# A change to a kernel

A Trainium2 kernel in raw Bass. Each change is traced through the code before it is run; then its result is given, and at the end why.

## The inputs

From the reference program:

~~~python
D_MODEL = 1024
BATCH = 1
SEQ = 512
DEPTH = 1
DEC_BATCH = 8
DEC_SEQ = 4
PAST_LEN = 4096
PAGE_SIZE = 128
N_META = 16
MIX_WIDTH = D_MODEL
GDN_WIDTH = MIX_WIDTH // 2
CONF_WIDTH = MIX_WIDTH - GDN_WIDTH
GDN_HEAD_DIM = 128
GDN_HEADS = GDN_WIDTH // GDN_HEAD_DIM
GDN_CONV = 4
GDN_CHUNK = 64
QKV_WIDTH = 3 * GDN_WIDTH
CONF_CONV = 31
IN_WIDTH = QKV_WIDTH + GDN_WIDTH + 2 * GDN_HEADS + 2 * CONF_WIDTH
N_KEYS = 128
N_EXPERTS = N_KEYS * N_KEYS
PEER_HEADS = 8
PEER_KEY_DIM = 128
PEER_TOPK = 16
PEER_BLOCK = 128
DT_MIN = 0.001
DT_MAX = 0.1
EPS = 1e-6
kernel_name = 'gdn_conformer_peer_hybrid_step'
_drawn_inputs = setup_inputs
def setup_inputs(seed: int = 0) -> dict:
    key = jax.random.key(seed)
    ks = jax.random.split(key, 24)
    f32 = jnp.float32
    def nrm(k, shape, scale):
        return scale * jax.random.normal(k, shape, f32)
    dt = jnp.exp(jax.random.uniform(ks[7], (DEPTH, GDN_HEADS), f32, math.log(DT_MIN), math.log(DT_MAX)))
    return {
        'x_prompt': nrm(ks[0], (BATCH, SEQ, D_MODEL), 1.0),
        'x_sample': nrm(ks[1], (DEC_BATCH, DEC_SEQ, D_MODEL), 1.0),
        'state_gdn': nrm(ks[2], (DEPTH, DEC_BATCH, GDN_HEADS, GDN_HEAD_DIM, GDN_HEAD_DIM), 0.05),
        'state_qkv_conv': nrm(ks[3], (DEPTH, DEC_BATCH, GDN_CONV - 1, QKV_WIDTH), 1.0),
        'state_conf_conv': nrm(ks[4], (DEPTH, DEC_BATCH, CONF_CONV - 1, CONF_WIDTH), 1.0),
        'meta_tokens': nrm(ks[5], (N_META, D_MODEL), 1.0),
        'norm_mix_w': 1.0 + nrm(ks[6], (DEPTH, D_MODEL), 0.02),
        'w_in': nrm(ks[8], (DEPTH, D_MODEL, IN_WIDTH), D_MODEL ** -0.5),
        'conv_qkv_w': nrm(ks[9], (DEPTH, GDN_CONV, QKV_WIDTH), GDN_CONV ** -0.5),
        'a_log': jnp.log(jax.random.uniform(ks[10], (DEPTH, GDN_HEADS), f32, 1.0, 16.0)),
        'dt_bias': dt + jnp.log(-jnp.expm1(-dt)),
        'gdn_norm_w': 1.0 + nrm(ks[11], (DEPTH, GDN_HEAD_DIM), 0.02),
        'conf_dw_w': nrm(ks[12], (DEPTH, CONF_CONV, CONF_WIDTH), CONF_CONV ** -0.5),
        'conf_dw_b': nrm(ks[13], (DEPTH, CONF_WIDTH), 0.02),
        'conf_ln_w': 1.0 + nrm(ks[14], (DEPTH, CONF_WIDTH), 0.02),
        'conf_ln_b': nrm(ks[15], (DEPTH, CONF_WIDTH), 0.02),
        'w_out': nrm(ks[16], (DEPTH, MIX_WIDTH, D_MODEL), MIX_WIDTH ** -0.5),
        'norm_ffn_w': 1.0 + nrm(ks[17], (DEPTH, D_MODEL), 0.02),
        'w_query': nrm(ks[18], (DEPTH, D_MODEL, PEER_HEADS * 2 * PEER_KEY_DIM), D_MODEL ** -0.5),
        'sub_keys': nrm(ks[19], (DEPTH, PEER_HEADS, 2, N_KEYS, PEER_KEY_DIM), PEER_KEY_DIM ** -0.5),
        'expert_u': nrm(ks[20], (DEPTH, N_EXPERTS, D_MODEL), D_MODEL ** -0.5),
        'expert_v': nrm(ks[21], (DEPTH, N_EXPERTS, D_MODEL), PEER_HEADS ** -0.5),
        'final_norm_w': 1.0 + nrm(ks[22], (D_MODEL,), 0.02),
    }
def setup_inputs(seed=0):
    import zlib
    import numpy as np
    out = dict(_drawn_inputs(seed))
    spreads = {}
    factors = {'gdn_norm_w': 36.311,
     'conf_ln_w': 29.482,
     'conf_ln_b': 30.477,
     'final_norm_w': 22.467,
     'norm_ffn_w': 16.386}
    for name, (base, spread) in spreads.items():
        noise = np.random.default_rng([zlib.crc32(name.encode()), seed]).standard_normal(out[name].shape)
        drawn = base * np.exp(spread * noise) if base else spread * noise
        out[name] = jnp.asarray(drawn.astype(out[name].dtype))
    for name, factor in factors.items():
        out[name] = (out[name] * factor).astype(out[name].dtype)
    return out
~~~

## The kernel

This version passes the check below. Parts that the changes do not touch are left out, as marked.

~~~python
from contextlib import ExitStack
import numpy as np
import concourse.bass as bass
from concourse import mybir
F32 = mybir.dt.float32
F32R = mybir.dt.float32r
U32 = mybir.dt.uint32
BF16 = mybir.dt.bfloat16
ALU = mybir.AluOpType
ACT = mybir.ActivationFunctionType
AX = mybir.AxisListType
P = 128
D = 1024
KT = D // P
META, SEQ, NSEQ, STEPS = 16, 512, 8, 4
TP = META + SEQ
TS = NSEQ * STEPS
NT = TP + TS
TB = 112
NTB = NT // TB
HALF = NT // 2
HEADS, DH = 4, 128
QC, CC = 4, 31
QKV, GW, CW = 1536, 512, 512
NQ, NG = QKV // P, CW // P
# ... lines 26 to 30 left out
PH, KD, NK, TOPK = 8, 128, 128, 16
NE = NK * NK
PAIRS = PH * TOPK
EPS = 1e-6
BIG = 1e30
LOWEST = -3.0e38
CHUNKS = [(0, 128), (128, 128), (256, 128), (384, 128), (512, 16), (TP, TS)]
SAMPLE = len(CHUNKS) - 1
# ... lines 39 to 41 left out
TSP = 128
TD = TPE - TSP
ND = 4
DB = TD // ND
NTP = 1 + ND
PT = [(0, TSP)] + [(TSP + DB * i, DB) for i in range(ND)]
LASTP = SEQ - TSP - (ND - 1) * DB
# ... lines 49 to 71 left out
class Steps:
    def __init__(self, sem, counts):
        self.sem, self.counts, self.n = sem, counts, 0
    def op(self, ins, *name):
        ins.then_inc(self.sem, 1)
        self.n += 1
        if name:
            self.counts[name] = self.n
        return ins
    def now(self, eng):
        if self.n:
            eng.wait_ge(self.sem, self.n)
    def wait(self, eng, *name):
        eng.wait_ge(self.sem, self.counts.get(name, 1))
# ... lines 86 to 97 left out
BLOCKS = linear_blocks()
# ... lines 99 to 102 left out
def build(nc, ins, outs, counts):
    (x_prompt, x_sample, state_gdn, state_qkv, state_conf, meta, norm_mix_w, w_in, conv_qkv_w, a_log,
     dt_bias, gdn_norm_w, conf_dw_w, conf_dw_b, conf_ln_w, conf_ln_b, w_out, norm_ffn_w, w_query,
     sub_keys, expert_uT, expert_u, expert_v, final_norm_w) = ins
    (y_prompt, y_sample, gdn_prompt, qkv_prompt, conf_prompt, gdn_sample, qkv_sample, conf_sample) = outs
# ... lines 108 to 114 left out
    with ctx:
        def at(name, shape, dt, word):
            return nc.alloc_sbuf_tensor_at(name, shape, dt, offset=base + 4 * word)
        base = -(-nc.sbuf_base // 64) * 64
        room = (nc.sbuf_top - base) // 4
        used = {"all": 0}
# ... lines 121 to 127 left out
        ident = place("ident", [P, P])
# ... lines 129 to 139 left out
        cols = place("cols", [P, 61])
        dwcols = place("dwcols", [P, CC * NG])
        w_wrow = used["all"]
        wrow = place("wrow", [P, D])
        w_xT = used["all"]
        xT = place("xT", [P, 2, KT, NT], F32R)
# ... lines 146 to 151 left out
        xn = place("xn", [P, 2, D], region="n")
        sq = place("sq", [P, D], region="n")
        ss = place("ss", [P, 3 * 8], region="n")
# ... lines 155 to 166 left out
        sqT = place("sqT", [P, NQ, NSEQ * (QC - 1)], region="m")
# ... lines 168 to 178 left out
        crow = place("crow", [61, P], region="c")
        dwrow = place("dwrow", [CC * NG, P], region="c")
        sconf = place("sconf", [120, 2, CW], region="c")
        sqkv = place("sqkv", [NSEQ * (QC - 1), QKV], region="c")
        scT = place("scT", [P, NG, NSEQ * (CC - 1)], region="c")
# ... lines 184 to 202 left out
        fs = place("fs", [P, 24], region="p")
# ... lines 204 to 233 left out
        lnst = at("lnst", [TB, NTB, 6 + 2 + 2], F32, late + 1088)
        sqb = [at(f"sqb{i}", [P, NT], F32, m0 + 512 + 1024 * i) for i in range(2)]
        RA2 = at("RA2", [P, 3 * CW], F32, raws)
        KTM = at("KTM", [TS, NSEQ * DH], F32, gdn0 + 512 * 3)
        ONB = [at(f"ONB{i}", [P, HEADS, DH], F32, raws + 3 * KT * WB + D + 512 * i) for i in range(2)]
        RA3 = at("RA3", [CC - 1 + TS, CW], F32, late + 1176 + 832)
        keysrow = at("keysrow", [P, 2 * PH, KD], F32, used["n"])
        wrs = raws - 4 * KT * WB
# ... lines 242 to 252 stand in the diff
        psum = ctx.enter_context(nc.psum_tensor("psum", [P, 8 * 512], F32))
        bank = [psum[:, 512 * i:512 * i + 512] for i in range(8)]
        xnP = psum[:, 1024:2048]
        def sem(name):
            return ctx.enter_context(nc.semaphore(name))
        V = Steps(sem("vector_done"), counts.setdefault("V", {}))
# ... lines 259 to 265 stand in the diff
        pair_in = [sem(f"pair_in{i}") for i in range(4)]
        u_high, u_low = sem("u_high"), sem("u_low")
        s_mm, gelu_done = sem("s_mm"), sem("gelu_done")
        act_out = [sem(f"act_out{i}") for i in range(2)]
        rowg_in = [sem(f"rowg_in{i}") for i in range(4)]
        dot_done, axpy_done = sem("dot_done"), sem("axpy_done")
        oh_ready, gate_mm, gate_bank = sem("oh_ready"), sem("gate_mm"), sem("gate_bank")
        gblk_out = [sem(f"gblk_out{i}") for i in range(2)]
        act_in = [sem(f"act_in{i}") for i in range(3)]
        g_in = [sem(f"g_in{i}") for i in range(2)]
        a_mul, a_high, a_low = sem("a_mul"), sem("a_high"), sem("a_low")
        v_high, v_low = sem("v_high"), sem("v_low")
        p_mm, y_bank = sem("p_mm"), sem("y_bank")
        hf_in = sem("hf_in")
        y_out = [sem(f"y_out{i}") for i in range(2)]
        out_done = sem("out_done")
        h2_done = sem("h2_done")
        ss_out = sem("ss_out")
        ss_in = [sem(f"ss_in{i}") for i in range(HEADS)]
        nb = len(BLOCKS)
        first = {k: next(b for b in range(nb) if BLOCKS[b][0] == k) for k in ("ab", "out", "query")}
# ... lines 287 to 356 left out
        def pair_landed(eng, n):
            m = n // 2
# ... lines 359 to 366 stand in the diff
            return range(by(e), by(e + 1))
        def unit_read(eng, u):
# ... lines 369 to 385 left out
        def conv_parts(dst, dstq, src, srcq, j):
            d3 = dstq.rearrange("p (q s) -> p q s", q=NSEQ)
            s3 = srcq.rearrange("p (q s) -> p q s", q=NSEQ)
            return (dst, src[:, j:j + TP]), (d3, s3[:, :, j:j + STEPS])
        block = ctx.enter_context(nc.Block())
# ... lines 391 to 405 stand in the diff
                             x_prompt[0, TSP:TSP + (ND - 1) * DB, :].rearrange("(t p) d -> p t d", p=DB)
                             ).then_inc(s, 16)
                sp.dma_start(dst[0:LASTP, ND, :], x_prompt[0, SEQ - LASTP:SEQ, :]).then_inc(s, 16)
# ... lines 409 to 415 stand in the diff
                             ).then_inc(out_done, 16)
                for hh in range(HEADS):
                    V.wait(sp, "low", first["out"] + hh // 2)
# ... lines 419 to 426 left out
                sp.dma_start(conf_prompt[0, 0], RA3[0:CC - 1, :]).then_inc(out_done, 16)
                sp.dma_start(conf_sample[0][:, CC - 1 - STEPS:, :], RA3[CC - 1:, :]).then_inc(out_done, 16)
                V.wait(sp, "su", SAMPLE - 1)
                sp.dma_start(gdn_prompt[0, 0].rearrange("h k v -> k h v"), state[:]).then_inc(out_done, 16)
                sp.wait_ge(out_done, 16 * 8)
            for b in range(nb):
                if b == first["out"] + 2:
                    mixer_io()
                    G.wait(sp, "cconv", 2)
# ... lines 436 to 444 stand in the diff
                        sp.dma_start(gdn_sample[0].rearrange("b h k v -> h k b v")[hh], SS[hh][:]
                                     ).then_inc(ss_out, 16)
                    sp.wait_ge(ss_out, 32 * (b - first["out"] - 3))
                if b >= 4:
                    V.wait(sp, "low", b - 4)
                at_ = 0
                for name, c0, n in BLOCKS[b][2]:
                    sp.dma_start(RAW[:, b % 4, :, at_:at_ + n], WEIGHTS[name][:, :, c0:c0 + n]
                                 ).then_inc(raw_in[b % 4], 16)
                    at_ += n
                if b == first["query"] + 5:
                    V.wait(sp, "h2", "last")
                    sp.dma_start(h2_dram[0], h[:, 0, :]).then_inc(h2_done, 16)
                    sp.dma_start(h2_dram[1:NTP, 0:DB, :].rearrange("t p d -> p t d"), h[0:DB, 1:NTP, :]
                                 ).then_inc(h2_done, 16)
            V.wait(sp, "xn", 2, NTP - 1)
            load_row(final_norm_w.rearrange("(a d) -> a d", a=1), row_in[2])
            Vw = expert_v[0].rearrange("(p k) d -> p k d", p=NK)
            def load_pair(m):
                slot = (m + 1) % 4
                if m < 4:
                    V.wait(sp, "low", nb - 1 - (nb - 1 - slot) % 4)
# ... lines 467 to 507 left out
            def store_y(t):
                V.wait(sp, "yo", t)
                if t == 0:
# ... lines 511 to 520 stand in the diff
                    load_g(e // 4 + 2)
                if e % 2 == 1:
# ... lines 523 to 526 left out
                if e == 16:
                    sp.wait_ge(s_mm, NK)
                    sp.dma_start(hf[:, 0, :], h2_dram[0]).then_inc(hf_in, 16)
                    sp.dma_start(hf[0:DB, 1:NTP, :], h2_dram[1:NTP, 0:DB, :].rearrange("t p d -> p t d")
                                 ).then_inc(hf_in, 16)
# ... lines 532 to 535 left out
            sp.wait_ge(y_out[0], 16 * 4)
            sp.wait_ge(y_out[1], 16 * 2)
        @block.gpsimd
        def _(pool):
            n = 0
            for dst, src in (
# ... lines 542 to 551 left out
                pool.dma_start(dst, src).then_inc(small_in, 16)
                n += 1
            assert n == 10
            def op(ins, *name):
                G.op(ins, *name)
                G.now(pool)
# ... lines 558 to 589 left out
            T.wait(pool, "xT", 1, NTB - 1, 1)
            V.wait(pool, "xn", 1, NTB - 1)
# ... lines 592 to 596 left out
            for c in (0, 2):
                if c == 2:
                    V.wait(pool, "low", first["out"] - 2)
# ... lines 600 to 621 left out
            for n in range(NK):
                pool.wait_ge(u_high, n + 1)
                pool.tensor_tensor(ws(n)[:, 1], raw(n), ws(n)[:, 0].bitcast(F32), ALU.subtract).then_inc(u_low, 1)
# ... lines 625 to 635 left out
                gather(expert_v[0], PAIRS + s_)
        @block.tensor
# ... lines 638 to 667 stand in the diff
                for u in range(UNIT0[b], UNIT0[b + 1]):
                    if u >= 4:
                        unit_read(pe, u - 4)
                    n = u - UNIT0[b]
                    for kt in range(KT):
                        for i, (pw, px) in enumerate(((0, 0), (0, 1), (1, 0))):
                            go = dict(start=(kt == 0 and i == 0), stop=(kt == KT - 1 and i == 2))
                            if kind == "out":
                                c0, c = PT[n]
                                last = mm(bank[u % 4][0:c, 0:WB], xT[:, px, kt, META + c0:META + c0 + c],
                                          W[:, pw, kt, :], **go)
                            else:
                                m, half = n // 2, n % 2
                                hw = PHALF if kind == "query" else HALF
# ... lines 682 to 687 stand in the diff
                    V.wait(pe, "scT")
                    for ci, (c0, c) in enumerate(CHUNKS):
                        last = pe.transpose(bank[4][0:c, 8 * ci:8 * ci + 8], abT[:, c0:c0 + c], ident[0:8, 0:8])
                    T.op(last, "ab")
                elif b == SC_CUM:
                    V.wait(pe, "g")
                    V.wait(pe, "gm")
                    for ci, (c0, c) in enumerate(CHUNKS):
# ... lines 696 to 698 left out
                        mm(bank[5][0:rows_, 8 * ci + 4:8 * ci + 8], (same_s if s_ else ones)[0:c, 0:rows_],
                           tok[0:c, GD, ci, :])
                    T.op(mm(bank[6][:, 0:TS], ones[0:TS, :], gm[:].rearrange("p b h -> p (b h)")), "cum")
                elif b >= SC_QK:
                    for c_ in (2 * (b - SC_QK), 2 * (b - SC_QK) + 1):
                        A.wait(pe, "qk2", c_)
                        for ci, (c0, c) in enumerate(CHUNKS):
# ... lines 706 to 712 stand in the diff
                scalars(b)
            A.wait(pe, "qtail")
# ... lines 715 to 718 left out
            for c in range(NQ):
                last = pe.transpose(bank[4 + c // 4][0:QC - 1 + TS, P * (c % 4):P * (c % 4) + P], qtail[:, c, :],
# ... lines 721 to 735 left out
            def tile(ci):
                c0, c = CHUNKS[ci]
# ... lines 738 to 838 left out
                else:
                    if ci:
                        V.wait(pe, "su", ci - 1)
# ... lines 842 to 880 left out
            def sample_state(hh):
                V.wait(pe, f"ktm{hh}", SAMPLE)
                for i in range(2):
                    if hh >= 2:
                        V.wait(pe, f"su{hh - 2}{i}", SAMPLE)
                    b_ = gbank(f"su{hh}{i}", SAMPLE)
                    for q in range(4):
                        last = mm(b_[:, P * q:P * q + P], KTM[0:TS, P * (4 * i + q):P * (4 * i + q) + P],
                                  SETS[0]["VN"][0:TS, hh, :])
                    T.op(last, f"su{hh}{i}", SAMPLE)
            V.wait(pe, "on", SAMPLE - 1)
# ... lines 892 to 916 stand in the diff
                T.op(last, "score", ct)
            for b in range(first["query"], nb):
                linear(b)
                i = b - first["query"]
# ... lines 921 to 955 left out
            for e in range(NK):
                pe.wait_ge(a_low, e + 1)
                pe.wait_ge(v_low, e + 1)
                for dt in ((4, 5, 6, 7, 2, 3, 0, 1) if e == 0 else range(KT)):
                    if e == 0:
# ... lines 961 to 964 left out
                        elif dt == 0:
                            pe.wait_ge(gelu_done, NK)
                    for i, (pw, pa) in enumerate(((0, 0), (0, 1), (1, 0))):
                        last = mm(bank[dt][:, 0:TD], ws(NK + e)[:, pw, dt * P:(dt + 1) * P], AR[:, e % 4, pa, :],
                                  start=(e == 0 and i == 0), stop=(e == NK - 1 and i == 2))
                    if e == NK - 1:
# ... lines 971 to 982 stand in the diff
            def fn(out, in_, f, *name, **kw):
                return A.op(act.activation(out, in_, f, **kw), *name)
            def high(b):
                n = sum(x[2] for x in BLOCKS[b][2])
                act.wait_ge(raw_in[b % 4], 16 * raw_count[b])
# ... lines 988 to 1011 stand in the diff
                kind, i, _ = BLOCKS[b]
                for u in range(UNIT0[b], UNIT0[b + 1]):
# ... lines 1014 to 1017 left out
                    cols_ = slice(half * HALF, (half + 1) * HALF)
# ... lines 1019 to 1028 left out
                    elif kind == "qkv":
# ... lines 1030 to 1035 left out
                        else:
# ... lines 1037 to 1040 left out
                            if c == 0:
                                V.wait(act, "sqT")
                            fn(x[:, :, 0:QC - 1], seqs(sqT[:, c, :]), ACT.Copy)
                            fn(qtail[:, c, :], bk[:, k - (QC - 1):HALF], ACT.Copy, "unit", u)
                    elif kind == "glu":
                        if n == 0 and i == 1:
                            V.wait(act, "xn", 1, NTB - 1)
                        if n == 0 and i >= 2:
                            V.wait(act, "low", first["out"] - 2)
# ... lines 1050 to 1052 left out
                        elif n == 1:
# ... lines 1054 to 1056 left out
                            if i == 0:
                                V.wait(act, "scT")
                            fn(x[:, :, 0:CC - 1], seqs(scT[:, i, :]), ACT.Copy)
                        else:
                            if n == 2 and b > GLUS[0]:
                                V.wait(act, "glu", BLOCKS[max(g for g in GLUS if g < b)][1])
                            fn(gate[:, cols_], src, ACT.Sigmoid, "unit", u)
# ... lines 1064 to 1072 stand in the diff
                    V.wait(act, "ab")
                    fn(tok[:, X2], tok[:, BETA], ACT.Exp, scale=-1.0)
                    fn(tok[:, X3], tok[:, GD], ACT.Abs)
                    A.now(act)
                    fn(tok[:, X3], tok[:, X3], ACT.Exp, scale=-1.0)
                    fn(dtb[:, HEADS:], dtb[:, HEADS:], ACT.Exp, "exps")
                elif b == SC_AB + 1:
# ... lines 1080 to 1107 left out
            V.wait(act, "low", first["out"] - 1)
            for i in range(3):
                fn(RA2[0:QC - 1 + TS, 512 * i:512 * i + 512], bank[4 + i][0:QC - 1 + TS, :], ACT.Copy, "tails")
            def tile(ci):
                c0, c = CHUNKS[ci]
# ... lines 1113 to 1158 left out
            def ln_tile(ci):
# ... lines 1160 to 1169 left out
                for c in range(NG):
                    fn(cT[:, c, t * TB:(t + 1) * TB], gbank("ln", ci)[:, c * TB:(c + 1) * TB], ACT.Silu, "ln", ci,
                       bias=cols[:, 56 + c:57 + c], scale=cols[:, 52 + c:53 + c])
            side_by_side(tile, ln_tile)
            V.wait(act, "delta")
            A.now(act)
# ... lines 1176 to 1190 stand in the diff
                    act.wait_ge(s_mm, n - 3)
                act.activation(ws(n)[:, 0], raw(n), ACT.Copy).then_inc(u_high, 1)
            def hi_v(e):
# ... lines 1194 to 1199 left out
                act.activation(ws(n)[:, 0], raw(n), ACT.Copy).then_inc(v_high, 1)
# ... lines 1201 to 1244 left out
            for e in range(NK):
# ... lines 1246 to 1250 left out
                act.activation(AR[:, e % 4, 0, :], act2[:, e // 2 % 3, e % 2, :], ACT.Copy).then_inc(a_high, 1)
# ... lines 1252 to 1254 left out
                if e == AX_END + 4:
                    V.wait(act, "hf", 0)
                    fn(yo[:, 1, :], hf[:, 0, :], ACT.Square, "ss", 3, 0, accum_out=fs[:, 0:1])
                if e == AX_END + 8:
                    V.wait(act, "ms", 3, 0)
                    fn(fs[:, 16:17], fs[:, 8:9], ACT.Sqrt, "rt", 3, 0)
            for dt in range(1, KT, 2):
# ... lines 1262 to 1270 stand in the diff
        def _(dve):
            def op(ins, *name):
                return V.op(ins, *name)
            def chain(ins, *name):
                V.op(ins, *name)
                V.now(dve)
            tt = dve.tensor_tensor
            def low(b):
                n = sum(x[2] for x in BLOCKS[b][2])
                A.wait(dve, "high", b)
                op(tt(WR[:, b % 2, 1, :, 0:n], RAW[:, b % 4, :, 0:n], WR[:, b % 2, 0, :, 0:n].bitcast(F32),
# ... lines 1282 to 1309 stand in the diff
                    T.wait(dve, "ab")
                    for ci, (c0, c) in enumerate(CHUNKS):
                        op(tt(tok[0:c, GD, ci, :], bank[4][0:c, 8 * ci:8 * ci + 4], dtb[0:c, 0:HEADS], ALU.add))
                        op(dve.tensor_copy(tok[0:c, BETA, ci, :], bank[4][0:c, 8 * ci + 4:8 * ci + 8]), "ab")
                elif b == SC_AB + 1:
                    A.wait(dve, "exps")
                    op(dve.tensor_scalar(tok[:, X2], tok[:, X2], 1.0, None, ALU.add))
# ... lines 1317 to 1335 left out
            def conformer_conv(c):
                if c == NG - 1:
                    T.wait(dve, "ab")
                for j in range(CC):
                    w = dwcols[:, NG * j + c:NG * j + c + 1]
                    V.now(dve)
                    for d, x in conv_parts(cT[:, c, 0:TP], cT[:, c, TP:], gext[c][:, 0:CEXT], gext[c][:, CEXT:], j):
                        if j == 0:
                            op(dve.tensor_scalar(d, x, w, cols[:, 48 + c:49 + c], ALU.mult, ALU.add))
                        else:
                            op(dve.scalar_tensor_tensor(d, x, w, d, ALU.mult, ALU.add))
# ... lines 1347 to 1352 stand in the diff
            T.wait(dve, "sqT")
            op(dve.tensor_copy(sqT[:].rearrange("p c n -> p (c n)"), bank[5][:, 0:24 * NQ]), "sqT")
            T.wait(dve, "scT")
# ... lines 1356 to 1364 stand in the diff
                if kind == "qkv":
                    for c in (2 * i, 2 * i + 1):
# ... lines 1367 to 1369 left out
                        for j in range(QC):
                            w = cols[:, NQ * j + c:NQ * j + c + 1]
# ... lines 1372 to 1413 left out
            def tile(ci):
                c0, c = CHUNKS[ci]
# ... lines 1416 to 1535 left out
            def sample_state(hh):
                if hh:
                    T.wait(dve, f"su{hh - 1}1", SAMPLE)
                op(tt(KTM[:].rearrange("p (b d) -> p b d", b=NSEQ),
                      SETS[0]["KE"][0:TS, hh, :].unsqueeze(1).to_broadcast([TS, NSEQ, DH]),
                      seq_of[:].unsqueeze(2).to_broadcast([TS, NSEQ, DH]), ALU.mult), f"ktm{hh}", SAMPLE)
                dve.wait_ge(ss_in[hh], 16)
                S_ = SS[hh]
                op(tt(S_[:], S_[:], gls[:, :, hh:hh + 1].to_broadcast([P, NSEQ, DH]), ALU.mult))
                yield
                V.now(dve)
                for i in range(2):
                    T.wait(dve, f"su{hh}{i}", SAMPLE)
                    op(tt(S_[:, 4 * i:4 * i + 4], S_[:, 4 * i:4 * i + 4],
                          gbank(f"su{hh}{i}", SAMPLE)[:, :].rearrange("p (q n) -> p q n", q=4), ALU.add),
                       f"su{hh}{i}", SAMPLE)
                V.counts["ss", hh] = V.n
# ... lines 1553 to 1555 left out
            for k in range(KT):
                A.wait(dve, "mixhigh", k)
                op(tt(xT[:, 1, k, :], mixer_out(k), xT[:, 0, k, :].bitcast(F32), ALU.subtract), "mixlow", k)
# ... lines 1559 to 1561 left out
            state_ = sample_state(1)
            next(state_)
            V.counts["mixer", "last"] = V.n
# ... lines 1565 to 1571 stand in the diff
                    n = PT[t][1]
# ... lines 1573 to 1586 stand in the diff
                V.now(dve)
                yield
                for c in range(n):
                    op(dve.max_index(besti_(c)[:, 0:8], best_(c)[:, 0:8], v(c)))
                V.now(dve)
# ... lines 1592 to 1665 left out
            dve.wait_ge(h2_done, 32)
# ... lines 1667 to 1716 left out
            for e in range(NK):
# ... lines 1718 to 1725 left out
                tt(ws(NK + e)[:, 1], raw(NK + e), ws(NK + e)[:, 0].bitcast(F32), ALU.subtract).then_inc(v_low, 1)
# ... lines 1727 to 1732 left out
                tt(AR[:, e % 4, 1, :], a_, AR[:, e % 4, 0, :].bitcast(F32), ALU.subtract).then_inc(a_low, 1)
                if e == AX_END + 2:
                    dve.wait_ge(axpy_done, PAIRS)
                    dve.wait_ge(hf_in, 32)
                    op(tt(hf[:, 0, :], hf[:, 0, :], acc[:], ALU.add), "hf", 0)
                if e == AX_END + 6:
                    A.wait(dve, "ss", 3, 0)
                    op(dve.tensor_scalar(fs[:, 8:9], fs[:, 0:1], 1.0 / D, EPS, ALU.mult, ALU.add), "ms", 3, 0)
                if e == AX_END + 10:
                    A.wait(dve, "rt", 3, 0)
                    dve.wait_ge(row_in[2], 16)
                    chain(dve.reciprocal(fs[:, 8:9], fs[:, 16:17]))
                    op(dve.scalar_tensor_tensor(yo[:, 0, :], hf[:, 0, :], fs[:, 8:9], wrow[:], ALU.mult, ALU.mult),
                       "yo", 0)
            for dt in range(0, KT, 2):
                dve.wait_ge(y_bank, dt + 1)
                op(dve.tensor_copy(yT[:, dt, :], bank[dt][:, 0:TD]), "yT", dt)
# ... lines 1750 to 1764 stand in the diff
                op(dve.tensor_scalar(fs[0:DB, 8 + t:9 + t], fs[0:DB, t:t + 1], 1.0 / D, EPS, ALU.mult, ALU.add),
                   "ms", 3, t)
            last_norm(NTP - 1)
INPUTS = ["x_prompt", "x_sample", "state_gdn", "state_qkv_conv", "state_conf_conv", "meta_tokens", "norm_mix_w",
          "w_in", "conv_qkv_w", "a_log", "dt_bias", "gdn_norm_w", "conf_dw_w", "conf_dw_b", "conf_ln_w",
          "conf_ln_b", "w_out", "norm_ffn_w", "w_query", "sub_keys", "expert_u", "expert_u_rows", "expert_v",
# ... lines 1771 to 1792 left out
~~~

## The check

Each version is built for the chip and then run in the instruction-level simulator with its race detector on. The run must end, and the outputs must be finite and agree with the reference within bounds. A version can fail by a data race, a semaphore race, a deadlock, NaN or inf, wrong values, a read of memory that it has not written, or a refusal by the build. The simulator fills memory that was never written with NaN and refuses most reads of bytes that still belong to an earlier tile.

## Change 1, to the kernel above

~~~diff
--- before.py
+++ after.py
@@ -242,11 +242,13 @@
         RAWP = at("RAWP", [P, 4, 2, D], F32, raws)
         WS = at("WS", [P, 4, 2, D], F32R, wrs)
         AR = place("AR", [P, 4, 2, TD], F32R, region="e")
+        w_Gt = used["e"]
         Gt = place("Gt", [P, 2, NGB, 4, GB], region="e")
         act2 = place("act2", [P, 3, 2, TD], region="e")
         yo = place("yo", [P, 2, D], region="e")
         sq2 = place("sq2", [P, D], region="e")
         assert used["e"] <= room - D
+        yoT = at("yoT", [P, 3, D], F32, w_Gt)
         hf = at("hf", [P, NTP, D], F32, w_xT)
         yT = at("yT", [P, KT, TD], F32, w_xT + NTP * D)
         assert NTP * D + KT * TD <= 2 * KT * NT
@@ -259,7 +261,8 @@
         A = Steps(sem("scalar_done"), counts.setdefault("A", {}))
         T = Steps(sem("tensor_done"), counts.setdefault("T", {}))
         G = Steps(sem("gpsimd_done"), counts.setdefault("G", {}))
-        h_in = [sem(f"h_in{i}") for i in range(2)]
+        x_in = [sem(f"x_in{t}") for t in range(NTB)]
+        h_in, keys_in = sem("h_in"), sem("keys_in")
         row_in = [sem(f"row_in{i}") for i in range(3)]
         small_in = sem("small_in")
         raw_in = [sem(f"raw_in{i}") for i in range(4)]
@@ -359,8 +362,12 @@
             eng.wait_ge(pair_in[(m + 1) % 4], 16 * (m // 4 + 1))
         def tile_rows(k, t):
             return (t * TB, TB) if k == 1 else PT[t]
+        def norm_bank(k, t, i):
+            return bank[(0 if k == 1 else 4) + 2 * (t % 2) + i]
         def xn_of(k, t):
             return xnS if k == 2 and t == 0 else xn[:, t % 2, :]
+        def yrow(t):
+            return yo[:, t, :] if t < 2 else yoT[:, t - 2, :]
         def axpys(e):
             def by(e_):
                 return min(max(e_ - AX_START, 0), AX_END - AX_START) * PAIRS // (AX_END - AX_START)
@@ -391,15 +398,13 @@
         @block.sync
         def _(sp):
             def load_rows(dst, s):
-                sp.dma_start(dst[0:META, 0, :], meta).then_inc(s, 16)
-                sp.dma_start(dst[META:TB, 0, :], x_prompt[0, 0:TB - META, :]).then_inc(s, 16)
-                sp.dma_start(dst[0:TB, 1:NTB - 1, :],
-                             x_prompt[0, TB - META:(NTB - 1) * TB - META, :].rearrange("(t p) d -> p t d", p=TB)
-                             ).then_inc(s, 16)
-                sp.dma_start(dst[0:TB - TS, NTB - 1, :],
-                             x_prompt[0, (NTB - 1) * TB - META:SEQ, :]).then_inc(s, 16)
-                sp.dma_start(dst[TB - TS:TB, NTB - 1, :],
-                             x_sample.rearrange("b s d -> (b s) d")).then_inc(s, 16)
+                sp.dma_start(dst[0:META, 0, :], meta).then_inc(s[0], 16)
+                for t in range(NTB):
+                    lo, hi = max(t * TB - META, 0), min((t + 1) * TB - META, SEQ)
+                    r0 = META if t == 0 else 0
+                    sp.dma_start(dst[r0:r0 + hi - lo, t, :], x_prompt[0, lo:hi, :]).then_inc(s[t], 16)
+                sp.dma_start(dst[TB - TS:TB, NTB - 1, :], x_sample.rearrange("b s d -> (b s) d")
+                             ).then_inc(s[NTB - 1], 16)
             def load_rows2(dst, s):
                 sp.dma_start(dst[:, 0, :], x_prompt[0, 0:TSP, :]).then_inc(s, 16)
                 sp.dma_start(dst[0:DB, 1:ND, :],
@@ -409,7 +414,7 @@
                 sp.dma_start(dst[LASTP:DB, ND, :], x_sample.rearrange("b s d -> (b s) d")).then_inc(s, 16)
             def load_row(w, s):
                 sp.dma_start(wrow[:], w.to_broadcast([P, D])).then_inc(s, 16)
-            load_rows(h, h_in[0])
+            load_rows(h, x_in)
             load_row(norm_mix_w, row_in[0])
             def mixer_io():
                 sp.dma_start(conf_sample[0][:, 0:CC - 1 - STEPS, :], state_conf[0][:, STEPS:CC - 1, :]
@@ -436,9 +441,10 @@
                     V.wait(sp, "mixlow", "last")
                     T.wait(sp, "mixer", "last")
                     A.wait(sp, "mixer", "last")
-                    load_rows2(h, h_in[1])
-                    sp.dma_start(keysrow[:], sub_keys[0].rearrange("h p k d -> k (h p) d")).then_inc(h_in[1], 16)
+                    load_rows2(h, h_in)
                     load_row(norm_ffn_w, row_in[1])
+                if b == first["out"] + 3:
+                    sp.dma_start(keysrow[:], sub_keys[0].rearrange("h p k d -> k (h p) d")).then_inc(keys_in, 16)
                 if b in (first["out"] + 4, first["out"] + 5):
                     for hh in (2 * (b - first["out"] - 4), 2 * (b - first["out"] - 4) + 1):
                         V.wait(sp, "ss", hh)
@@ -511,10 +517,10 @@
                     sp.dma_start(y_prompt[0, 0:TSP, :], yo[:, 0, :]).then_inc(y_out[0], 16)
                 elif t < ND:
                     c0 = PT[t][0]
-                    sp.dma_start(y_prompt[0, c0:c0 + DB, :], yo[0:DB, t % 2, :]).then_inc(y_out[t % 2], 16)
+                    sp.dma_start(y_prompt[0, c0:c0 + DB, :], yrow(t)[0:DB, :]).then_inc(y_out[t % 2], 16)
                 else:
-                    sp.dma_start(y_prompt[0, SEQ - LASTP:SEQ, :], yo[0:LASTP, t % 2, :]).then_inc(y_out[t % 2], 16)
-                    sp.dma_start(y_sample.rearrange("b s d -> (b s) d"), yo[LASTP:DB, t % 2, :]
+                    sp.dma_start(y_prompt[0, SEQ - LASTP:SEQ, :], yrow(t)[0:LASTP, :]).then_inc(y_out[t % 2], 16)
+                    sp.dma_start(y_sample.rearrange("b s d -> (b s) d"), yrow(t)[LASTP:DB, :]
                                  ).then_inc(y_out[t % 2], 16)
             for e in range(NK):
                 if e % 4 == 3 and e // 4 + 2 < NK // 4:
@@ -638,30 +644,30 @@
         def _(pe):
             mm = pe.matmul
             G.wait(pe, "ident")
-            pe.wait_ge(small_in, 160)
-            pe.transpose(bank[4][:, 0:61], crow[:], ident[0:61, 0:61])
-            T.op(pe.transpose(bank[4][:, 128:128 + CC * NG], dwrow[:], ident[0:CC * NG, 0:CC * NG]), "cols")
-            for c in range(NQ):
-                last = pe.transpose(bank[5][:, 24 * c:24 * c + 24], sqkv[:, P * c:P * c + P], ident[0:24, 0:24])
-            T.op(last, "sqT")
-            for c in range(NG):
-                for r in range(2):
-                    last = pe.transpose(bank[6 + c // 2][:, 240 * (c % 2) + 120 * r:240 * (c % 2) + 120 * r + 120],
-                                        sconf[:, r, P * c:P * c + P], ident[0:120, 0:120])
-            T.op(last, "scT")
-            def norm(k):
-                for t in range(NTB):
-                    V.wait(pe, "xn", k, t)
-                    n = tile_rows(k, t)[1]
-                    for i in range(2):
-                        if t >= 2:
-                            V.wait(pe, "xlow", k, t - 2, i)
-                        for j in range(4):
-                            last = pe.transpose(bank[2 * (t % 2) + i][:, j * n:(j + 1) * n],
-                                                xn_of(k, t)[0:n, (4 * i + j) * P:(4 * i + j + 1) * P],
-                                                ident[0:n, 0:n])
-                        T.op(last, "xT", k, t, i)
-            def linear(b):
+            def constants():
+                pe.wait_ge(small_in, 160)
+                pe.transpose(bank[4][:, 0:61], crow[:], ident[0:61, 0:61])
+                T.op(pe.transpose(bank[4][:, 128:128 + CC * NG], dwrow[:], ident[0:CC * NG, 0:CC * NG]), "cols")
+                for c in range(NQ):
+                    last = pe.transpose(bank[5][:, 24 * c:24 * c + 24], sqkv[:, P * c:P * c + P], ident[0:24, 0:24])
+                T.op(last, "sqT")
+                for c in range(NG):
+                    for r in range(2):
+                        last = pe.transpose(bank[6 + c // 2][:, 240 * (c % 2) + 120 * r:240 * (c % 2) + 120 * r + 120],
+                                            sconf[:, r, P * c:P * c + P], ident[0:120, 0:120])
+                T.op(last, "scT")
+            def norm_tile(k, t):
+                V.wait(pe, "xn", k, t)
+                n = tile_rows(k, t)[1]
+                for i in range(2):
+                    if t >= 2:
+                        V.wait(pe, "xlow", k, t - 2, i)
+                    for j in range(4):
+                        last = pe.transpose(norm_bank(k, t, i)[:, j * n:(j + 1) * n],
+                                            xn_of(k, t)[0:n, (4 * i + j) * P:(4 * i + j + 1) * P],
+                                            ident[0:n, 0:n])
+                    T.op(last, "xT", k, t, i)
+            def linear(b, between=lambda n: None):
                 kind, _, parts = BLOCKS[b]
                 V.wait(pe, "low", b)
                 W = WR[:, b % 2]
@@ -682,6 +688,7 @@
                                 last = mm(bank[u % 4][:, 0:hw], W[:, pw, kt, m * P:(m + 1) * P],
                                           xT[:, px, kt, half * hw:(half + 1) * hw], **go)
                     T.op(last, "unit", u)
+                    between(n)
             def scalars(b):
                 if b == SC_AB:
                     unit_read(pe, UNIT0[first["ab"] + 1] - 1)
@@ -706,7 +713,10 @@
                             last = mm(bank[7][0:c, 8 * ci + c_:8 * ci + c_ + 1], sqb[c_ % 2][:, c0:c0 + c],
                                       ones[:, 0:1])
                         T.op(last, "qk2", c_)
-            norm(1)
+            for t in range(NTB):
+                norm_tile(1, t)
+                if t == 2:
+                    constants()
             V.wait(pe, "xlow", 1, NTB - 1, 1)
             for b in range(first["out"]):
                 linear(b)
@@ -892,25 +902,28 @@
             A.wait(pe, "ln", LN + NTB - 1)
             sample_state(0)
             V.wait(pe, "mixlow", "last")
-            for b in range(first["out"], first["query"]):
+            for b in range(first["out"], first["query"] - 1):
                 linear(b)
-                if b - first["out"] < HEADS - 1:
-                    sample_state(b - first["out"] + 1)
+                sample_state(b - first["out"] + 1)
+            def last_out(n):
+                if n == 1:
+                    V.wait(pe, f"su{HEADS - 1}1", SAMPLE)
+                    pe.wait_ge(keys_in, 16)
+                    for i in range(4):
+                        for j in range(4):
+                            last = pe.transpose(bank[4 + i][:, j * P:(j + 1) * P], keysrow[:, 4 * i + j, :], ident[:])
+                    T.op(last, "keys")
+                for t in {2: (0,), 3: (1,), 4: (2, 3, 4)}.get(n, ()):
+                    if t == 0:
+                        A.wait(pe, "keys")
+                    norm_tile(2, t)
+            linear(first["query"] - 1, last_out)
             unit_read(pe, UNIT0[first["query"]] - 1)
-            V.wait(pe, f"su{HEADS - 1}1", SAMPLE)
-            pe.wait_ge(h_in[1], 80)
-            for i in range(4):
-                for j in range(4):
-                    last = pe.transpose(bank[4 + i][:, j * P:(j + 1) * P], keysrow[:, 4 * i + j, :], ident[:])
-            T.op(last, "keys")
-            norm(2)
-            V.wait(pe, "xlow", 2, NTB - 1, 1)
+            V.wait(pe, "xlow", 2, NTP - 1, 1)
             def score(ct):
                 unit_read(pe, UNIT0[first["query"]] + 2 * ct + 1)
                 if ct >= 2:
                     A.wait(pe, "score", ct - 2)
-                else:
-                    A.wait(pe, "keys")
                 for t, (c0, c) in enumerate(PT):
                     o_ = bank[5 + 2 * (ct % 2)][:, 0:P] if t == 0 else bank[4 + 2 * (ct % 2)][0:c, (t - 1) * P:t * P]
                     last = mm(o_, qT[:, ct % 2, c0:c0 + c], keysT[:, ct, :])
@@ -971,12 +984,15 @@
                         last.then_inc(y_bank, 1)
                 if e < NK - 1:
                     last.then_inc(p_mm, 1)
-            V.wait(pe, "yT", KT - 2)
-            A.wait(pe, "yT", KT - 1)
+            pe.wait_ge(hf_in, 32)
+            for d in range(KT):
+                t, i = 1 + d // 2, d % 2
+                (A if d % 2 else V).wait(pe, "yT", d)
+                mm(bank[d][0:DB, :], ident[0:DB, 0:DB], hf[0:DB, t, 512 * i:512 * i + 512], start=True, stop=False)
             for t in range(1, NTP):
                 for j in range(KT):
-                    last = pe.transpose(psum[0:DB, 1024 * (t - 1) + j * P:1024 * (t - 1) + (j + 1) * P],
-                                        yT[:, j, (t - 1) * DB:t * DB], ident[:])
+                    last = mm(psum[0:DB, 1024 * (t - 1) + j * P:1024 * (t - 1) + (j + 1) * P],
+                              yT[:, j, (t - 1) * DB:t * DB], ident[:], start=False, stop=True)
                 T.op(last, "y", t)
         @block.scalar
         def _(act):
@@ -988,24 +1004,26 @@
                 if b >= 2:
                     T.wait(act, "unit", UNIT0[b - 1] - 1)
                 fn(WR[:, b % 2, 0, :, 0:n], RAW[:, b % 4, :, 0:n], ACT.Copy, "high", b)
-            def norm(k):
-                act.wait_ge(h_in[k - 1], 80)
-                V.wait(act, "ss0", k)
-                for t in range(NTB):
-                    n = tile_rows(k, t)[1]
-                    if k == 2:
-                        V.wait(act, "h2", t)
-                    fn(sq[0:n], h[0:n, t, :], ACT.Square, "ss", k, t, accum_out=ss[0:n, t:t + 1])
-                    A.now(act)
-                V.wait(act, "ms", k)
-                fn(ss[:, 16:16 + NTB], ss[:, 8:8 + NTB], ACT.Sqrt, "rt", k)
-                for t in range(NTB):
-                    for i in range(2):
-                        T.wait(act, "xT", k, t, i)
-                        c0, n = tile_rows(k, t)
-                        fn(xT[:, 0, 4 * i:4 * i + 4, c0:c0 + n],
-                           bank[2 * (t % 2) + i][:, 0:4 * n].rearrange("p (k n) -> p k n", k=4), ACT.Copy,
-                           "xhigh", k, t, i)
+            def square(k, t):
+                n = tile_rows(k, t)[1]
+                if t == 0:
+                    V.wait(act, "ss0", k)
+                if k == 1:
+                    act.wait_ge(x_in[t], 32 if t in (0, NTB - 1) else 16)
+                else:
+                    V.wait(act, "h2", t)
+                A.now(act)
+                fn(sq[0:n], h[0:n, t, :], ACT.Square, "ss", k, t, accum_out=ss[0:n, t:t + 1])
+            def root(k, t):
+                V.wait(act, "ms", k, t)
+                fn(ss[:, 16 + t:17 + t], ss[:, 8 + t:9 + t], ACT.Sqrt, "rt", k, t)
+            def xhigh(k, t):
+                c0, n = tile_rows(k, t)
+                for i in range(2):
+                    T.wait(act, "xT", k, t, i)
+                    fn(xT[:, 0, 4 * i:4 * i + 4, c0:c0 + n],
+                       norm_bank(k, t, i)[:, 0:4 * n].rearrange("p (k n) -> p k n", k=4), ACT.Copy,
+                       "xhigh", k, t, i)
             def seqs(ap):
                 return ap.rearrange("p (q s) -> p q s", q=NSEQ)
             def evacuate(b):
@@ -1064,9 +1082,16 @@
             def silu(c):
                 V.wait(act, "qconv", c)
                 fn(qkvT[:, c, :], qkvT[:, c, :], ACT.Silu, "silu", c)
+            for t in range(NTB):
+                square(1, t)
+                if t:
+                    root(1, t - 1)
+            root(1, NTB - 1)
+            xhigh(1, 0)
             high(0)
+            for t in range(1, NTB):
+                xhigh(1, t)
             high(1)
-            norm(1)
             G.wait(act, "zeros")
             def scalars(b):
                 if b == SC_AB:
@@ -1176,15 +1201,23 @@
             for k in range(KT):
                 fn(xT[:, 0, k, :], mixer_out(k), ACT.Copy, "mixhigh", k)
             A.counts["mixer", "last"] = A.n
-            for b in range(first["out"], first["query"]):
+            for b in range(first["out"], first["query"] - 1):
                 high(b + 2)
-            norm(2)
-            act.wait_ge(h2_done, 32)
+            square(2, 0)
+            square(2, 1)
+            root(2, 0)
+            T.wait(act, "keys")
             for i in range(4):
-                if i == 0:
-                    T.wait(act, "keys")
                 fn(keysT[:, 4 * i:4 * i + 4, :], bank[4 + i][:, :].rearrange("p (k n) -> p k n", k=4), ACT.Copy,
                    "keys")
+            root(2, 1)
+            for t in range(2, NTP):
+                square(2, t)
+                root(2, t)
+                xhigh(2, t - 2)
+            xhigh(2, NTP - 2)
+            xhigh(2, NTP - 1)
+            high(first["query"] + 1)
             def hi_u(n):
                 pair_landed(act, n)
                 if n >= 4:
@@ -1262,9 +1295,10 @@
                 act.wait_ge(y_bank, dt + 1)
                 fn(yT[:, dt, :], bank[dt][:, 0:TD], ACT.Copy, "yT", dt)
             for t in range(1, NTP):
-                V.wait(act, "hf", t)
+                T.wait(act, "y", t)
                 A.now(act)
-                fn(sq2[0:DB, :], hf[0:DB, t, :], ACT.Square, "ss", 3, t, accum_out=fs[0:DB, t:t + 1])
+                fn(sq2[0:DB, :], psum[0:DB, 1024 * (t - 1):1024 * t], ACT.Square, "ss", 3, t,
+                   accum_out=fs[0:DB, t:t + 1])
                 V.wait(act, "ms", 3, t)
                 fn(fs[0:DB, 16 + t:17 + t], fs[0:DB, 8 + t:9 + t], ACT.Sqrt, "rt", 3, t)
         @block.vector
@@ -1282,28 +1316,25 @@
                       ALU.subtract), "low", b)
             def rsqrt_in(src, dst, scale):
                 chain(dve.tensor_scalar(dst, src, scale, EPS, ALU.mult, ALU.add))
-            def norm(k):
-                A.wait(dve, "ss", k, NTB - 1)
-                op(dve.tensor_scalar(ss[:, 8:8 + NTB], ss[:, 0:NTB], 1.0 / D, EPS, ALU.mult, ALU.add), "ms", k)
-                A.wait(dve, "rt", k)
-                chain(dve.reciprocal(ss[:, 8:8 + NTB], ss[:, 16:16 + NTB]))
-                dve.wait_ge(row_in[k - 1], 16)
-                def lows(t):
-                    for i in range(2):
-                        A.wait(dve, "xhigh", k, t, i)
-                        c0, n = tile_rows(k, t)
-                        o_ = (slice(None), slice(4 * i, 4 * i + 4), slice(c0, c0 + n))
-                        op(tt(xT[:, 1][o_], bank[2 * (t % 2) + i][:, 0:4 * n].rearrange("p (k n) -> p k n", k=4),
-                              xT[:, 0][o_].bitcast(F32), ALU.subtract), "xlow", k, t, i)
-                for t in range(NTB):
-                    if t >= 2:
-                        T.wait(dve, "xT", k, t - 2, 1)
-                    n = tile_rows(k, t)[1]
-                    op(dve.scalar_tensor_tensor(xn_of(k, t)[0:n, :], h[0:n, t, :], ss[0:n, 8 + t:9 + t], wrow[0:n, :],
-                                                ALU.mult, ALU.mult), "xn", k, t)
-                    if t:
-                        lows(t - 1)
-                lows(NTB - 1)
+            def xnorm(k, t):
+                A.wait(dve, "ss", k, t)
+                op(dve.tensor_scalar(ss[:, 8 + t:9 + t], ss[:, t:t + 1], 1.0 / D, EPS, ALU.mult, ALU.add), "ms", k, t)
+                A.wait(dve, "rt", k, t)
+                chain(dve.reciprocal(ss[:, 8 + t:9 + t], ss[:, 16 + t:17 + t]))
+                if t == 0:
+                    dve.wait_ge(row_in[k - 1], 16)
+                if t >= 2:
+                    T.wait(dve, "xT", k, t - 2, 1)
+                n = tile_rows(k, t)[1]
+                op(dve.scalar_tensor_tensor(xn_of(k, t)[0:n, :], h[0:n, t, :], ss[0:n, 8 + t:9 + t], wrow[0:n, :],
+                                            ALU.mult, ALU.mult), "xn", k, t)
+            def xlow(k, t):
+                c0, n = tile_rows(k, t)
+                for i in range(2):
+                    A.wait(dve, "xhigh", k, t, i)
+                    o_ = (slice(None), slice(4 * i, 4 * i + 4), slice(c0, c0 + n))
+                    op(tt(xT[:, 1][o_], norm_bank(k, t, i)[:, 0:4 * n].rearrange("p (k n) -> p k n", k=4),
+                          xT[:, 0][o_].bitcast(F32), ALU.subtract), "xlow", k, t, i)
             def scalars(b):
                 if b == SC_AB:
                     G.wait(dve, "masks")
@@ -1347,6 +1378,14 @@
                     V.counts["cconv", c] = V.n
                     yield
             op(dve.memset(ss[:], 1.0), "ss0", 1)
+            for t in range(NTB):
+                xnorm(1, t)
+                if t:
+                    xlow(1, t - 1)
+                if t == 1:
+                    low(0)
+            xlow(1, NTB - 1)
+            low(1)
             T.wait(dve, "cols")
             op(dve.tensor_copy(cols[:], bank[4][:, 0:61]))
             op(dve.tensor_copy(dwcols[:], bank[4][:, 128:128 + CC * NG]))
@@ -1356,9 +1395,6 @@
             for i in range(2):
                 chain(dve.tensor_copy(scT[:, 2 * i:2 * i + 2, :].rearrange("p c n -> p (c n)"),
                                       bank[6 + i][:, 0:480]), "scT")
-            low(0)
-            low(1)
-            norm(1)
             conv1 = conformer_conv(1)
             for b in range(first["out"]):
                 kind, i, _ = BLOCKS[b]
@@ -1565,7 +1601,7 @@
             for b in range(first["out"], first["query"]):
                 i = BLOCKS[b][1]
                 if i == 0:
-                    dve.wait_ge(h_in[1], 80)
+                    dve.wait_ge(h_in, 64)
                     op(dve.memset(ss[:], 1.0), "ss0", 2)
                 for t in range(NTP):
                     T.wait(dve, "unit", UNIT0[b] + t)
@@ -1573,14 +1609,23 @@
                     x = h[0:n, t, i * WB:(i + 1) * WB]
                     op(tt(x, x, bank[(UNIT0[b] + t) % 4][0:n, 0:WB], ALU.add), "unit", UNIT0[b] + t)
                     V.counts["h2", t] = V.n
+                    if b == first["query"] - 1:
+                        if t >= 1:
+                            xnorm(2, t - 1)
+                        if t >= 2:
+                            xlow(2, t - 2)
                 for _ in state_:
                     pass
                 if i < HEADS - 2:
                     state_ = sample_state(i + 2)
                     next(state_)
-                low(b + 2)
+                if b < first["query"] - 1:
+                    low(b + 2)
             V.counts["h2", "last"] = V.n
-            norm(2)
+            xnorm(2, NTP - 1)
+            xlow(2, NTP - 2)
+            xlow(2, NTP - 1)
+            low(first["query"] + 1)
             def top(best_, besti_, v, n):
                 for c in range(n):
                     op(dve.max(best_(c)[:, 0:8], v(c)))
@@ -1750,15 +1795,9 @@
             def last_norm(t):
                 A.wait(dve, "rt", 3, t)
                 chain(dve.reciprocal(fs[0:DB, 8 + t:9 + t], fs[0:DB, 16 + t:17 + t]))
-                if t == 2:
-                    dve.wait_ge(y_out[0], 16)
-                elif t >= 3:
-                    dve.wait_ge(y_out[t % 2], 16 * (t // 2))
-                op(dve.scalar_tensor_tensor(yo[0:DB, t % 2, :], hf[0:DB, t, :], fs[0:DB, 8 + t:9 + t], wrow[0:DB, :],
-                                            ALU.mult, ALU.mult), "yo", t)
+                op(dve.scalar_tensor_tensor(yrow(t)[0:DB, :], psum[0:DB, 1024 * (t - 1):1024 * t],
+                                            fs[0:DB, 8 + t:9 + t], wrow[0:DB, :], ALU.mult, ALU.mult), "yo", t)
             for t in range(1, NTP):
-                T.wait(dve, "y", t)
-                op(tt(hf[0:DB, t, :], hf[0:DB, t, :], psum[0:DB, 1024 * (t - 1):1024 * t], ALU.add), "hf", t)
                 if t >= 2:
                     last_norm(t - 1)
                 A.wait(dve, "ss", 3, t)
~~~

### Trace

1. The diff hunk by hunk.
   - SBUF: `w_Gt` and `yoT` ([P, 3, D] over the `Gt` words) are added.
   - Semaphores: `x_in[0..4]`, `h_in` and `keys_in` replace `h_in[0..1]`.
   - Helpers: `norm_bank` (banks 0-3 for k=1, 4-7 for k=2) and `yrow`.
   - SP: `load_rows` goes per tile, `load_rows2` counts on `h_in`, `keysrow` is loaded at `first["out"] + 3`, and `store_y` uses `yrow`.
   - PE: `constants()` moves behind tile 2 of the first norm. `norm_tile` replaces `norm`, and `last_out` puts keys and norm 2 inside the last out block. The tail adds `hf` by an identity matmul into the bank.
   - ACT: `square`, `root` and `xhigh` replace `norm`. Their order is new, and `act.wait_ge(h2_done, 32)` goes.
   - DVE: `xnorm` and `xlow` per tile, with `low(0)`, `low(1)` and `low(first["query"] + 1)` moved. `last_norm` reads PSUM.

2. Sizes. TP = 528, TS = 32, NT = 560, NTB = 5. Loads: t=0 has `meta` plus prompt rows 0:96, two DMAs, 32. t=1..3 have one each, 16. t=4 has lo=432, hi=512, 80 rows at 0:80, plus the sample at 80:112, 32. The ACT wait `32 if t in (0, NTB - 1) else 16` agrees, and every row of every tile is covered.

3. Second load. `load_rows2` issues a first tile, a middle block, the LASTP rows and the sample: four DMAs, 64, which is what `dve.wait_ge(h_in, 64)` asks. `keys_in` gets one DMA, 16. The keys load follows the mixer waits in SP order, so its destination keeps the ordering it had.

4. Tail. The identity matmul for d goes to bank d, which is columns 512*d, with t = 1 + d//2 and i = d%2. Could it overwrite a bank before `yT` has left it? `(A if d % 2 else V).wait(pe, "yT", d)` closes that, since odd dt are copied by ACT and even by DVE. `hf` is awaited by `pe.wait_ge(hf_in, 32)`. The `start=True` clears the whole bank's bits over the written quadrants and sets them on 512 columns, so the later `start=False` matmuls add, as the PSUM page of the Trainium skill describes.

5. Tail readers. ACT reads the two banks of t after `T.wait(act, "y", t)`. DVE reads them in `last_norm(t)` after `A.wait(dve, "rt", 3, t)`, which follows the ACT square of the same t. `last_norm(t - 1)` beside square t touches other banks. `yoT` is written only after every expert matmul, hence after the gate products. `y_out[0]` receives t=0, 2 and 4 (two DMAs): 64. `y_out[1]` receives 32. Both final waits match.

6. First norm, ACT order. The lines are `for t in range(NTB): square(1, t); if t: root(1, t - 1)`, then `root(1, NTB - 1)`, then `xhigh(1, 0)`. Counting `scalar_done`: sq0=1, sq1=2, rt0=3, sq2=4, rt1=5, sq3=6, rt2=7, sq4=8, rt3=9, rt4=10, xhigh(1,0,0)=11, xhigh(1,0,1)=12. Each root first does `V.wait(act, "ms", k, t)`.

7. First norm, DVE order. `ss0`=1. At t=0 `xnorm(1, 0)` gives ms0=2, reciprocal=3, xn0=4. At t=1 `xnorm(1, 1)` gives ms1=5, reciprocal=6, xn1=7, then `if t: xlow(1, t - 1)` gives 8 and 9, then `low(0)`=10. At t=2 the ms of tile 2 is 11.

8. Does `xlow(1, 0)` at t=1 find its operand? It begins with `A.wait(dve, "xhigh", k, t, i)`, so DVE needs `scalar_done` >= 11. DVE has reached `vector_done` = 7.

9. Where is ACT then? sq0, sq1, rt0 (ms0=2 met), sq2, rt1 (ms1=5 met) and sq3 all run, so `scalar_done` = 6. The next entry is `root(1, 2)`, which waits for `vector_done` >= 11. That value is reached only by the tile 2 `tensor_scalar`, behind `xlow(1, 0)` and `low(0)` in DVE program order.

10. Can another path supply either count? `vector_done` is raised only through V on DVE and `scalar_done` only through A on ACT. The overview page of the Trainium skill gives each engine one instruction stream with its own program counter, so a blocked wait holds everything behind it. `Steps.wait` uses the recorded exact count; the fallback of 1 belongs to a name not yet recorded, and ("ms", 1, 2) and ("xhigh", 1, 0, 0) are both recorded by `V.op` and `A.op`. ACT stays at 6 needing V >= 11, and DVE stays at 7 needing A >= 11. Neither depends on timing.

11. Could PE loosen it? PE writes tile 0 into banks 0 and 1, tile 1 into banks 2 and 3, then waits for xn of tile 2, also from DVE. It only joins the wait.

12. Second norm, for the same shape. In the last out block DVE at t=2 runs `xnorm(2, 1)` and `xlow(2, 0)`. ACT runs `square(2, 2)`, `root(2, 2)`, then `xhigh(2, 0)`. `root(2, 2)` needs the ms of `xnorm(2, 2)`, issued at t=3 behind `xlow(2, 0)`, which needs `xhigh(2, 0)`. This is a second cycle of the same kind, never reached.

13. `h2_done`: what its removed ACT wait guarded lies in placement lines left out, so nothing is concluded; it also comes after the stall.

14. Weighing. Loads, counts, tail accumulation and `yoT` close. The cycle between ACT's `root(1, 2)` and DVE's `xlow(1, 0)` stands on every schedule, at the very start, before any output can be wrong. The forecast is a hang with ACT, DVE and PE waiting in the first norm.

Verdict before the run: it deadlocks (chance of passing: 3 in 100).

### Result

The version deadlocked.

~~~text
DeadlockException: Deadlock detected!
simulate(): machine quiescent with 11 timeline(s) still parked — deadlock:
  Core 0: DVE waits for ACT, ACT waits for DVE.
  Core 0: DVE is stuck at I-17675 (TensorTensor, kernel.py:1336): scalar_done (Sem101) is 6 and must be >= 11. ACT I-15165 (Activation, kernel.py:1000) would add 1, but ACT is stuck at it; 376 more instructions would add to it.
  Core 0: ACT is stuck at I-15165 (Activation, kernel.py:1000): vector_done (Sem100) is 7 and must be >= 11. DVE I-17675 (TensorTensor, kernel.py:1336) would add 1, but DVE is stuck at it; 1462 more instructions would add to it.
  Core 0: SP is stuck at I-199 (DMACopy, kernel.py:458): vector_done (Sem100) is 7 and must be >= 10. DVE I-17675 (TensorTensor, kernel.py:1336) would add 1, but DVE is stuck at it; 1462 more instructions would add to it.
  Core 0: PL is stuck at I-1243 (EventSemaphore, just before kernel.py:598): tensor_done (Sem102) is 4 and must be >= 13. PE I-2928 (Matmult, kernel.py:666) would add 1, but comes 4 i
~~~

## Trying a fix

Steps 8 to 10 found it: the DVE line (`scalar_done` 6, needs 11) is `xlow(1, 0)`; the ACT line (`vector_done` 7, needs 11) is `root(1, 2)`. The message is cut at PL. Each `xhigh` must precede the root two tiles later, also in step 12's cycle.

~~~diff
--- before.py
+++ after.py
@@ -1087,9 +1087,11 @@
                 if t:
                     root(1, t - 1)
+                if t >= 2:
+                    xhigh(1, t - 2)
+                if t == 2:
+                    high(0)
             root(1, NTB - 1)
-            xhigh(1, 0)
-            high(0)
-            for t in range(1, NTB):
-                xhigh(1, t)
+            xhigh(1, NTB - 2)
+            xhigh(1, NTB - 1)
             high(1)
             G.wait(act, "zeros")
@@ -1214,6 +1216,6 @@
             for t in range(2, NTP):
                 square(2, t)
+                xhigh(2, t - 2)
                 root(2, t)
-                xhigh(2, t - 2)
             xhigh(2, NTP - 2)
             xhigh(2, NTP - 1)
~~~

ACT now gives `xhigh(1, 0)` and `high(0)` before `root(1, 2)`, and each later `xhigh` before the root whose `ms` stands behind its `xlow`; norm 2 follows the same order. Counts are recorded anew and no buffer is added. The remaining risk is a fault the stall hid: the removed `h2_done` wait may have guarded words shared with `h`, and the PSUM tail has not yet run. Passing is more likely than not. Chance of passing: 70 in 100.

The patched version stopped with an error in the simulator.

~~~text
RuntimeError: I-15115: start=False matmul into psum outside an open accumulation group in that PSUM bank (none started, already stopped, or the data belongs to another group): missing start=True?
~~~

### A second try, on top of the first

The first fault is gone: neither norm is in the message, and the refusal comes from an accumulating matmul. A fault it hid now shows. The message gives no line for I-15115; the likely place is the tail, where the change made `start=False` matmuls of the transposes. One identity matmul opens a group over all 512 columns of `bank[d]`. Four `yT` matmuls of 128 columns follow, each with `stop=True`. The `stop=True` of j=0 already closes the group of bank 0, so j=1 finds it "already stopped"; step 4 weighed only the written bits. By the message, each `start=False` here needs an open group. `stop` on j % 4 == 3 alone might serve, but pairing each `yT` matmul with an identity matmul on the same 128 columns assumes nothing about part of a group. The printed `linear` and expert groups stop only at their last matmul.

~~~diff
--- before.py
+++ after.py
@@ -987,11 +987,10 @@
             pe.wait_ge(hf_in, 32)
             for d in range(KT):
-                t, i = 1 + d // 2, d % 2
                 (A if d % 2 else V).wait(pe, "yT", d)
-                mm(bank[d][0:DB, :], ident[0:DB, 0:DB], hf[0:DB, t, 512 * i:512 * i + 512], start=True, stop=False)
             for t in range(1, NTP):
                 for j in range(KT):
-                    last = mm(psum[0:DB, 1024 * (t - 1) + j * P:1024 * (t - 1) + (j + 1) * P],
-                              yT[:, j, (t - 1) * DB:t * DB], ident[:], start=False, stop=True)
+                    o_ = psum[0:DB, 1024 * (t - 1) + j * P:1024 * (t - 1) + (j + 1) * P]
+                    mm(o_, ident[0:DB, 0:DB], hf[0:DB, t, j * P:(j + 1) * P], start=True, stop=False)
+                    last = mm(o_, yT[:, j, (t - 1) * DB:t * DB], ident[:], start=False, stop=True)
                 T.op(last, "y", t)
         @block.scalar
~~~

Every group now opens and closes over the same 128 columns before the next opens in that bank. A later `start=True` clears written bits, not data, so finished columns stay, and no finished column is added to again. All `yT` waits come before the first write, so no bank is overwritten early; the `T` counts are unchanged. The remaining risk is in left-out lines, such as the words that the removed `h2_done` wait guarded, or the tolerance after the identity products. Chance of passing: 80 in 100.

The patched version passed the check.

The run confirms both reorderings and the paired groups together, though no hunk was tested alone and the version was not run on a chip. The patch cures the deadlock. Whether the check had refused j=0 or j=1 stays open. ACT's squares of tiles 3 and 4 no longer run ahead of `high(0)`, and no identity matmul starts before the last `yT` copy.

## Why change 1 failed

Each engine has one instruction stream, as the overview page of the Trainium skill says, so two waits, each with its producer behind the other wait, close a cycle on any schedule; a chip would hang too. Before the change, one `ms` and one `rt` served all tiles, ahead of every `xhigh` and `xlow`.

In this kernel the simulator lets a `start=False` matmul only into an open group, which `stop=True` closes. The old tail's transposes accumulated nothing. By the PSUM page `last_mm` has no observable effect on hardware, so the early stop alone would not spoil the sums there. The second patch therefore meets the check's rule on groups; it does not remove a fault that a chip would meet.

The trace in hindsight. The forecast of a hang was right. Steps 6 to 9 decided it, and their counts hold. PE's four counted groups of transposes, two for each of tiles 0 and 1, match `tensor_done` 4. The second cycle in step 12 is real by the code, though not run; in the patched version `xhigh(2, 0)` precedes `root(2, 2)`.

Step 14 is false where it says that the tail accumulation closes. Step 4 argued from the written bits, and rightly for a chip, but passed over the check's accumulation groups: one group was opened over 512 columns, and each of the four matmuls of 128 columns in it had `stop=True`.

Step 13 left the removed `h2_done` wait open; the patched version passes without it. Step 5's claim that `yoT` follows the gate products leans partly on left-out lines, and the patched version keeps that placement.

To carry over. When work that depends on itself across engines is reordered, write the engines' program orders side by side and follow each wait to its producer and to the waits ahead of that producer, including unrelated work such as `low(0)` slotted between tiles. A producer may stand behind another wait, as long as the chain never leads back to the first wait. For a PSUM accumulation, follow `start` and `stop` matmul by matmul as well as the written bits.
